# Start of the input projection: initial loads of x and w_in shared between two DMA issuers, the first two weight chunks taken in halves, warm-up matmuls and early transposes moved

A Trainium2 kernel in raw Bass, reviewed for correctness before it was run.

## The reference

~~~python
import jax, jax.numpy as jnp
from jax import lax
import numpy as np
D_MODEL = 2048
BATCH = 1
SEQ = 256
DEPTH = 1
CHUNK = 64
D_PLE = 256
FOX_HEAD_DIM = 64
FOX_WIDTH = D_MODEL // 2
FOX_HEADS = FOX_WIDTH // FOX_HEAD_DIM
Q_BLOCK = 128
SSD_HEAD_DIM = 64
SSD_WIDTH = D_MODEL // 2
SSD_HEADS = SSD_WIDTH // SSD_HEAD_DIM
SSD_GROUPS = 2
SSD_STATE = 128
SSD_CONV = 4
SSD_CONV_DIM = SSD_WIDTH + 2 * SSD_GROUPS * SSD_STATE
MIX_WIDTH = FOX_WIDTH + SSD_WIDTH
IN_SPLITS = [
    FOX_WIDTH,
    FOX_WIDTH,
    FOX_WIDTH,
    FOX_HEADS,
    SSD_WIDTH,
    SSD_GROUPS * SSD_STATE,
    SSD_GROUPS * SSD_STATE,
    SSD_WIDTH,
    SSD_HEADS,
]
IN_COLS = int(sum(IN_SPLITS))
D_FF = 5632
FFN_CONV = 3
EPS = 1e-6
kernel_name = "hybrid_fox_ssd_convffn_ple"
def rmsnorm(u, w):
    uf = u.astype(jnp.float32)
    y = uf * lax.rsqrt(jnp.mean(uf * uf, axis=-1, keepdims=True) + EPS)
    return (y * w.astype(jnp.float32)).astype(u.dtype)
def causal_dwconv(u, w, b):
    K = w.shape[0]
    S = u.shape[1]
    up = jnp.pad(u, ((0, 0), (K - 1, 0), (0, 0)))
    return sum(up[:, k:k + S] * w[k] for k in range(K)) + b
def fox_attention(q, k, v, f_logit, b_f):
    Bsz, S, _ = q.shape
    H, Dh = FOX_HEADS, FOX_HEAD_DIM
    scale = Dh ** -0.5
    qh = q.reshape(Bsz, S, H, Dh).transpose(0, 2, 1, 3).astype(jnp.float32)
    kh = k.reshape(Bsz, S, H, Dh).transpose(0, 2, 1, 3).astype(jnp.float32)
    vh = v.reshape(Bsz, S, H, Dh).transpose(0, 2, 1, 3).astype(jnp.float32)
    log_f = jax.nn.log_sigmoid(f_logit.astype(jnp.float32) + b_f.astype(jnp.float32))
    c = jnp.cumsum(log_f, axis=1).transpose(0, 2, 1)
    n_blk = S // Q_BLOCK
    q_blk = qh.reshape(Bsz, H, n_blk, Q_BLOCK, Dh).transpose(2, 0, 1, 3, 4)
    c_blk = c.reshape(Bsz, H, n_blk, Q_BLOCK).transpose(2, 0, 1, 3)
    k_pos = jnp.arange(S)
    def one_block(args):
        qb, cb, i = args
        s = jnp.einsum('bhqd,bhkd->bhqk', qb, kh) * scale
        s = s + cb[..., :, None] - c[..., None, :]
        q_pos = i * Q_BLOCK + jnp.arange(Q_BLOCK)
        mask = k_pos[None, :] <= q_pos[:, None]
        s = jnp.where(mask[None, None], s, -jnp.inf)
        pr = jax.nn.softmax(s, axis=-1)
        return jnp.einsum('bhqk,bhkd->bhqd', pr, vh)
    out = lax.map(one_block, (q_blk, c_blk, jnp.arange(n_blk)))
    out = out.transpose(1, 0, 3, 2, 4).reshape(Bsz, S, H * Dh)
    return out.astype(q.dtype)
def ssd_mixer(xs, Bm, Cm, z, dt_raw, conv_w, conv_b, dt_bias, A_log, D_skip, norm_w):
    Bsz, S, _ = xs.shape
    H, P, G, N, L = SSD_HEADS, SSD_HEAD_DIM, SSD_GROUPS, SSD_STATE, CHUNK
    nc = S // L
    xbc = jnp.concatenate([xs, Bm, Cm], axis=-1)
    xbc = jax.nn.silu(causal_dwconv(xbc, conv_w, conv_b))
    xs, Bm, Cm = jnp.split(xbc, [SSD_WIDTH, SSD_WIDTH + G * N], axis=-1)
    xc = xs.astype(jnp.float32).reshape(Bsz, nc, L, H, P)
    Bc = Bm.astype(jnp.float32).reshape(Bsz, nc, L, G, N)
    Cc = Cm.astype(jnp.float32).reshape(Bsz, nc, L, G, N)
    dt = jax.nn.softplus(dt_raw.astype(jnp.float32) + dt_bias.astype(jnp.float32))
    A = -jnp.exp(A_log.astype(jnp.float32))
    dtc = dt.reshape(Bsz, nc, L, H)
    a_cum = jnp.cumsum(dtc * A, axis=2)
    rep = H // G
    Bh = jnp.repeat(Bc, rep, axis=3)
    Ch = jnp.repeat(Cc, rep, axis=3)
    causal = jnp.tril(jnp.ones((L, L), dtype=bool))
    seg = a_cum[:, :, :, None, :] - a_cum[:, :, None, :, :]
    decay = jnp.exp(jnp.where(causal[None, None, :, :, None], seg, -jnp.inf))
    CB = jnp.einsum('bclgn,bcsgn->bcgls', Cc, Bc)
    CB = jnp.repeat(CB, rep, axis=2)
    y_diag = jnp.einsum('bchls,bclsh,bcsh,bcshp->bclhp', CB, decay, dtc, xc)
    decay_to_end = jnp.exp(a_cum[:, :, -1:, :] - a_cum)
    states = jnp.einsum('bcshn,bcsh,bcsh,bcshp->bchpn', Bh, decay_to_end, dtc, xc)
    chunk_decay = jnp.exp(a_cum[:, :, -1, :])
    def step(h, inp):
        st, dec = inp
        return h * dec[..., None, None] + st, h
    h0 = jnp.zeros((Bsz, H, P, N), jnp.float32)
    _, h_prev = lax.scan(step, h0, (states.transpose(1, 0, 2, 3, 4), chunk_decay.transpose(1, 0, 2)))
    h_prev = h_prev.transpose(1, 0, 2, 3, 4)
    y_off = jnp.einsum('bclhn,bchpn,bclh->bclhp', Ch, h_prev, jnp.exp(a_cum))
    y = y_diag + y_off + D_skip.astype(jnp.float32)[:, None] * xc
    y = y.reshape(Bsz, S, H * P)
    y = y * jax.nn.silu(z.astype(jnp.float32))
    return rmsnorm(y, norm_w).astype(xs.dtype)
def setup_inputs(seed: int = 0) -> dict:
    key = jax.random.key(seed)
    ks = jax.random.split(key, 24)
    f32 = jnp.float32
    def nrm(k, shape, scale):
        return jax.random.normal(k, shape, f32) * scale
    def gain(k, shape):
        return 1.0 + 0.05 * jax.random.normal(k, shape, f32)
    dt0 = jnp.exp(jax.random.uniform(ks[8], (DEPTH, SSD_HEADS), f32,
                                     np.log(1e-3).astype(np.float32), np.log(1e-1).astype(np.float32)))
    dt_bias = dt0 + jnp.log(-jnp.expm1(-dt0))
    return {
        "x": jax.random.normal(ks[0], (BATCH, SEQ, D_MODEL), f32),
        "p": jax.random.normal(ks[1], (DEPTH, BATCH, SEQ, D_PLE), f32),
        "mix_norm_w": gain(ks[2], (DEPTH, D_MODEL)),
        "w_in": nrm(ks[3], (DEPTH, D_MODEL, IN_COLS), D_MODEL ** -0.5),
        "fox_forget_bias": jax.random.uniform(ks[4], (DEPTH, FOX_HEADS), f32, 1.0, 4.0),
        "ssd_conv_w": nrm(ks[5], (DEPTH, SSD_CONV, SSD_CONV_DIM), SSD_CONV ** -0.5),
        "ssd_conv_b": nrm(ks[6], (DEPTH, SSD_CONV_DIM), 0.02),
        "ssd_dt_bias": dt_bias,
        "ssd_A_log": jnp.log(jax.random.uniform(ks[7], (DEPTH, SSD_HEADS), f32, 1.0, 16.0)),
        "ssd_D": gain(ks[9], (DEPTH, SSD_HEADS)),
        "ssd_norm_w": gain(ks[10], (DEPTH, SSD_WIDTH)),
        "w_out": nrm(ks[11], (DEPTH, MIX_WIDTH, D_MODEL), MIX_WIDTH ** -0.5),
        "ffn_norm_w": gain(ks[12], (DEPTH, D_MODEL)),
        "w_gate_up": nrm(ks[13], (DEPTH, D_MODEL, 2 * D_FF), D_MODEL ** -0.5),
        "ffn_conv_w": nrm(ks[14], (DEPTH, FFN_CONV, D_FF), FFN_CONV ** -0.5),
        "ffn_conv_b": nrm(ks[15], (DEPTH, D_FF), 0.02),
        "w_down": nrm(ks[16], (DEPTH, D_FF, D_MODEL), D_FF ** -0.5),
        "ple_norm_w": gain(ks[17], (DEPTH, D_MODEL)),
        "w_ple_gate": nrm(ks[18], (DEPTH, D_MODEL, D_MODEL), D_MODEL ** -0.5),
        "w_ple_proj": nrm(ks[19], (DEPTH, D_PLE, D_MODEL), D_PLE ** -0.5),
        "final_norm_w": gain(ks[20], (D_MODEL,)),
    }
def reference(x, p, mix_norm_w, w_in, fox_forget_bias, ssd_conv_w, ssd_conv_b, ssd_dt_bias,
              ssd_A_log, ssd_D, ssd_norm_w, w_out, ffn_norm_w, w_gate_up, ffn_conv_w,
              ffn_conv_b, w_down, ple_norm_w, w_ple_gate, w_ple_proj, final_norm_w):
    split_idx = [int(v) for v in np.cumsum(IN_SPLITS)[:-1]]
    for i in range(DEPTH):
        h = rmsnorm(x, mix_norm_w[i])
        u = h @ w_in[i]
        q, k, v, f_logit, xs, Bm, Cm, z, dt_raw = jnp.split(u, split_idx, axis=-1)
        y_fox = fox_attention(q, k, v, f_logit, fox_forget_bias[i])
        y_ssd = ssd_mixer(xs, Bm, Cm, z, dt_raw, ssd_conv_w[i], ssd_conv_b[i], ssd_dt_bias[i],
                          ssd_A_log[i], ssd_D[i], ssd_norm_w[i])
        x = x + jnp.concatenate([y_fox, y_ssd], axis=-1) @ w_out[i]
        h = rmsnorm(x, ffn_norm_w[i])
        g, up = jnp.split(h @ w_gate_up[i], [D_FF], axis=-1)
        g = causal_dwconv(g, ffn_conv_w[i], ffn_conv_b[i])
        x = x + (jax.nn.silu(g) * up) @ w_down[i]
        h = rmsnorm(x, ple_norm_w[i])
        gate = jax.nn.sigmoid(h @ w_ple_gate[i])
        x = x + gate * (p[i] @ w_ple_proj[i])
    return rmsnorm(x, final_norm_w)
_drawn_inputs = setup_inputs
def setup_inputs(seed=0):
    import zlib
    import numpy as np
    out = dict(_drawn_inputs(seed))
    spreads = {}
    factors = {'ssd_conv_b': 3.428, 'ffn_conv_b': 6.964, 'ple_norm_w': 8.0}
    for name, (base, spread) in spreads.items():
        noise = np.random.default_rng([zlib.crc32(name.encode()), seed]).standard_normal(out[name].shape)
        drawn = base * np.exp(spread * noise) if base else spread * noise
        out[name] = __import__('jax').numpy.asarray(drawn.astype(out[name].dtype))
    for name, factor in factors.items():
        out[name] = (out[name] * factor).astype(out[name].dtype)
    return out
~~~

## The kernel before

This version passed the check below.

Parts that the change does not touch are left out, as marked.

~~~python
from contextlib import ExitStack
import concourse.bass as bass
from concourse import mybir
F32 = mybir.dt.float32
F32R = mybir.dt.float32r
BF16 = mybir.dt.bfloat16
ALU = mybir.AluOpType
ACT = mybir.ActivationFunctionType
AX_X = mybir.AxisListType.X
P = 128
EPS = 1e-6
MASKED = -1e30
RING = 4
CHUNK = 1024
COLS = 512
MT = COLS // P
HALF = COLS // 2
CONV_STEPS = 7
GATE_STEPS = 8
Z_STEPS = 3
def build(nc, x, p, mix_norm_w, w_in, fox_forget_bias, ssd_conv_w, ssd_conv_b, ssd_dt_bias, ssd_A_log,
          ssd_D, ssd_norm_w, w_out, ffn_norm_w, w_gate_up, ffn_conv_w, ffn_conv_b, w_down, ple_norm_w,
          w_ple_gate, w_ple_proj, final_norm_w, out):
    _, T, D = x.shape
    TT = T // P
    KD = D // P
    DP = p.shape[3]
    H = fox_forget_bias.shape[1]
    W = ssd_norm_w.shape[1]
    HD = W // H
    WT = W // P
    CW = ssd_conv_w.shape[2]
    GN = (CW - W) // 2
    G = GN // P
    CT = CW // P
    F = ffn_conv_w.shape[2]
    FT = F // P
    KC = ssd_conv_w.shape[1]
    KF = ffn_conv_w.shape[1]
    assert T == 256 and TT == 2 and DP == 2 * P and HD == 64 and KC == 4 and KF == 3 and G == 2
    NU = F // (2 * P)
    KU = KD // 2
# ... lines 43 to 50 left out
    class Group:
        def __init__(self, name, view, col, operand, banks, chunks, by_token=False, cols=COLS):
            self.name, self.view, self.col, self.operand = name, view, col, operand
            self.banks, self.chunks, self.by_token, self.cols = banks, chunks, by_token, cols
            self.wide = cols < COLS
    SET_A, SET_B, SET_C, SET_D = (2, 3), (4, 5), (0, 1), (6, 7)
    KP = KD // 2
# ... lines 58 to 69 left out
    OUT_SETS, DOWN_SETS = (SET_B, SET_A, SET_C, SET_D), (SET_C, SET_A, SET_B, SET_D)
# ... lines 71 to 76 left out
    KDN = FT // 2
    NDN = D // COLS
    n_ple = n_down + NDN * KDN
    PROJ_AT = 6
    GATE_BANKS, PROJ_BANKS = (SET_C, SET_A), SET_B
    tail = []
    for i in range(NDN):
        pg = Group(f"pg{i}", wpg_v, COLS * i, "h", GATE_BANKS[i % 2], KP, by_token=True)
        tail += [(pg, c) for c in range(KP)]
        tail.insert(-(KP - PROJ_AT), (Group(f"pp{i}", wpp_v, COLS * i, "p", PROJ_BANKS, 1, by_token=True), 0))
    n_last = n_ple + (NDN - 1) * (KP + 1)
    assert n_ffn % RING == 0 and n_down % RING == 0 and n_ple % RING == 0 and NU % 2 == 0 and KU % RING == 0 and KDN % RING == 2
    X_PIECES = [(0, 1), (1, 2)] + [(a, a + 2) for a in range(2, KD // 2, 2)]
    def last_of(steps, base):
        return {g.name: base + i for i, (g, c) in enumerate(steps)}
    done = last_of(front, 0) | last_of(tail, n_ple)
    ctx = ExitStack()
    with ctx:
        def sb(name, shape, dt=F32):
            return ctx.enter_context(nc.sbuf_tensor(name, shape, dt))
        def sem(name):
            return ctx.enter_context(nc.semaphore(name))
        xtok = sb("xtok", [P, TT, D])
        h_parts = sb("h_parts", [P, KD, 2, T], F32R)
        hHi, hLo = h_parts[:, :, 0, :], h_parts[:, :, 1, :]
        w_raw = sb("w_raw", [P, RING, CHUNK])
# ... lines 103 to 117 left out
        top = [0]
        def at(name, shape, dt=F32, offset=None):
            size = 4 if dt != BF16 else 2
            for n in shape[1:]:
# ... lines 122 to 127 left out
        ROWS_AHEAD = 4
# ... lines 129 to 150 left out
        ssd_rows_dram = nc.dram_tensor("ssd_rows_dram", [H, 3 * P], F32)
        fox_rows_dram = nc.dram_tensor("fox_rows_dram", [H, T], F32)
# ... lines 153 to 190 left out
        ps = ctx.enter_context(nc.psum_tensor("ps", [P, 8, 512], F32))
        par_ffn, par_ple = (par[:, 0, i * KD:(i + 1) * KD] for i in range(2))
        o = 2 * KD
        par_ssdn, o = par[:, 0, o:o + WT], o + WT
        par_cb, o = par[:, 0, o:o + CT], o + CT
        par_fb = par[:, 0, o:o + FT]
        par_spans = (o + FT, KC * CT + FT, 2 * FT)
        assert max(par_spans) <= P
        par_cw = [par[:, 1, i * CT:(i + 1) * CT] for i in range(KC)]
        par_fw = [par[:, 1, KC * CT:KC * CT + FT], par[:, 2, 0:FT], par[:, 2, FT:2 * FT]]
        w_landed = [sem(f"w_landed{s}") for s in range(RING)]
        w_hi_made, w_lo_made, w_used = sem("w_hi_made"), sem("w_lo_made"), sem("w_used")
        first_landed, first_hi_made, first_lo_made = map(sem, ("first_landed", "first_hi_made", "first_lo_made"))
        gain_landed, gain_turned, gain_copied = sem("gain_landed"), sem("gain_turned"), sem("gain_copied")
        par_landed, p_landed = sem("par_landed"), sem("p_landed")
        tables_loaded, idle_in_made = sem("tables_loaded"), sem("idle_in_made")
        x_landed = [sem(f"x_landed{j}") for j in range(len(X_PIECES))]
        fd_landed, small_landed, alog_landed = sem("fd_landed"), sem("small_landed"), sem("alog_landed")
        pool_step, consts_made, masks_made = sem("pool_step"), sem("consts_made"), sem("masks_made")
        par_turned, par_copied, p_turned, p_hi_made, p_lo_made = map(
            sem, ("par_turned", "par_copied", "p_turned", "p_hi_made", "p_lo_made"))
        x_turned, x_new = sem("x_turned"), sem("x_new")
        h_hi_made, h_lo_made = sem("h_hi_made"), sem("h_lo_made")
        x_squared, x_summed, root_made, rms_col_made, rms_spread, rms_made = map(
            sem, ("x_squared", "x_summed", "root_made", "rms_col_made", "rms_spread", "rms_made"))
# ... lines 216 to 240 left out
        ffn_part, ffn_step, ffn_silu, ffn_act, ffn_hi, ffn_lo = map(
            sem, ("ffn_part", "ffn_step", "ffn_silu", "ffn_act", "ffn_hi", "ffn_lo"))
        ffn_out, ffn_gain, gain_fin_landed, stored = map(sem, ("ffn_out", "ffn_gain", "gain_fin_landed", "stored"))
        gate_first, ple_sig, ple_mul, out_added, out_squared, out_gained = map(
            sem, ("gate_first", "ple_sig", "ple_mul", "out_added", "out_squared", "out_gained"))
        out_sum_made, out_root_made, out_rms_made = map(sem, ("out_sum_made", "out_root_made", "out_rms_made"))
        out_final, out_final_act = sem("out_final"), sem("out_final_act")
        block = ctx.enter_context(nc.Block())
        def load_chunk(sp, n, src, q=0):
            if n >= RING:
                sp.wait_ge(w_lo_made, n + RING * q - RING + 1)
            sp.dma_start(w_raw[:, n % RING, :].rearrange("p (a c) -> p a c", a=src.shape[1]), src).then_inc(w_landed[n % RING], 16)
        def load_unit_chunk(sp, n, src, q=0):
            if n >= RING:
                sp.wait_ge(w_lo_made, n + RING * q - RING + 1)
            for a in range(2):
                sp.dma_start(w_raw[:, n % RING, a * COLS:(a + 1) * COLS].rearrange("p (b c) -> p b c", b=2),
                             src[:, a, :, :]).then_inc(w_landed[n % RING], 16)
        def landed(n, q):
            in_ffn = n_ffn <= n < n_down
            halves = min(max(n - n_ffn + RING, 0), n_down - n_ffn) // RING
            return w_landed[n % RING], 16 * (n // RING + 1 + halves + q * (2 if in_ffn else 1))
        def parts(n):
            if n_last <= n < n_last + KP - 1:
                return last_hi[:, n - n_last, :], last_lo[:, n - n_last, :]
            return w_hi[:, n % RING, :], w_lo[:, n % RING, :]
        def make_hi(act, n, q=0):
            act.wait_ge(*landed(n, q))
            if RING <= n < n_last:
                act.wait_ge(w_used, n + RING * q - RING + 1)
            elif n >= n_last + KP - 1:
                act.wait_ge(w_used, n_last)
            act.activation(parts(n)[0], w_raw[:, n % RING, :], ACT.Copy).then_inc(w_hi_made, 1)
        def make_lo(dve, n, q=0):
            dve.wait_ge(w_hi_made, n + RING * q + 1)
            hi, lo = parts(n)
            dve.tensor_tensor(lo, w_raw[:, n % RING, :], hi, ALU.subtract).then_inc(w_lo_made, 1)
        def chunk_of(g, c):
            k = CHUNK // g.cols
            return g.view[:, k * c:k * c + k, g.col:g.col + g.cols]
        def multiply_by_pass(pe, n, tiles, bank_of, hi_made, lo_made, turn=None):
            def one_pass(parts_, part):
                for i, k, m, start, stop in tiles:
# ... lines 284 to 288 left out
            top_k = max(k for _, k, _, _, _ in tiles)
            pe.wait_ge(*hi_made)
            pe.wait_ge(h_hi_made, top_k + 1)
            one_pass(w_hi, 0)
            pe.wait_ge(h_lo_made, top_k + 1)
            one_pass(w_hi, 1)
            if turn is not None:
                turn()
            pe.wait_ge(*lo_made)
            return one_pass(w_lo, 0)
        def multiply_wide(pe, n, both_of, bank_of, first, last, q=0):
            pe.wait_ge(w_lo_made, n + RING * q + 1)
            tiles = CHUNK // P
            for i in range(tiles):
# ... lines 303 to 307 left out
                mm = pe.matmul(ps[:, bank_of[m], :], hi, both.rearrange("p b t -> p (b t)"),
                               start=False, stop=last and k == tiles // len(bank_of) - 1, skip_group_check=True)
            return mm.then_inc(w_used, 1)
        def pair_tiles(first, last):
            return [(kk, m, first and kk == 0, last and kk == 1) for kk in range(2) for m in range(MT)]
        WIDE_BANKS = ((0, 1, 2, 3), (4, 5, 6, 7))
# ... lines 314 to 320 left out
        def multiply_group(pe, n, g, c, only=(0, 1)):
            opHi, opLo = {"h": (hHi, hLo), "mix": (mixHi, mixLo), "p": (pHi, pLo)}[g.operand]
            first, last = c == 0, c == g.chunks - 1
            if g.wide:
                return multiply_wide(pe, n, lambda k: h_parts[:, 4 * c + k, :, :], g.banks, first, last)
            pe.wait_ge(w_lo_made, n + 1)
            order = [(kk, t) for t in range(TT) for kk in range(2)] if last else [(kk, t) for kk in range(2) for t in range(TT)]
            for i, (kk, t) in enumerate(order):
# ... lines 329 to 338 left out
            if n < n_last or (last and only == (1,)):
                mm.then_inc(w_used, 1)
        evacuated = {"q0": (dve_evac, 1)} | {n: (part_added, i + 1) for i, n in enumerate(wide_names)}
        evacuated |= {f"v{i}": (v_lo_made, TT * (i + 1)) for i in range(2)}
        NORM = KD // 2
# ... lines 344 to 354 left out
        bank_user = {}
        def wait_banks(pe, name, banks):
            waits = {}
            for b in banks:
# ... lines 359 to 364 left out
        LEAD = 3
        TURN_AFTER = 2
# ... lines 367 to 437 left out
        SQUARE_X_AT = (4, 6)
        SPREAD1_AT = 4
        U_IN, U_TAPS, U_SILU, U_ACT, U_HI, U_LO = LEAD, LEAD + 1, LEAD + 2, LEAD + 3, LEAD + 4, LEAD + 4
        assert U_LO < KU
        GROUP = KP + 1
        SIG_AT, MUL_AT, ADD_AT, SQUARE_AT, GAIN_AT = (GROUP - 1 + LEAD + j for j in (0, 1, 4, 5, 6))
# ... lines 444 to 450 left out
        S_BANKS = (0, 1, 7)
        TURN_BANK, SPARE_BANK = 6, 7
        X_BANKS = (0, 1, 6, 7)
        XS_BANKS = (0, 1, 6, 7)
        groups = {g.name: g for g in in_groups + out_groups}
        s_bank = lambda h: S_BANKS[h % 3]
        @block.sync
        def _(sp):
            as_rows = lambda a: a.rearrange("(r p) -> r p", p=P)
            x_v = x[0].rearrange("(t p) n -> p t n", p=P)
            for j, (a, b) in enumerate(X_PIECES):
                cols = slice(2 * a * P, 2 * b * P)
                sp.dma_start(xtok[:, :, cols], x_v[:, :, cols]).then_inc(x_landed[j], 16)
                if j == 0:
                    sp.dma_start(w_raw[:, 0, 0:COLS], win_v[:, 0, front[0][0].col:front[0][0].col + COLS]).then_inc(first_landed, 16)
                    sp.dma_start(w_raw[:, 0, COLS:CHUNK], win_v[:, 1, front[0][0].col:front[0][0].col + COLS]).then_inc(w_landed[0], 16)
                elif j < RING:
                    load_chunk(sp, j, chunk_of(*front[j]))
            load_chunk(sp, RING, chunk_of(*front[RING]))
            load_chunk(sp, RING + 1, chunk_of(*front[RING + 1]))
            sp.dma_start(ptok[:, :, :], p[0, 0].rearrange("(t p) c -> p t c", p=P)).then_inc(p_landed, 16)
            sp.dma_start(bias_tok[:, 0:H], fox_forget_bias[0:1, :].to_broadcast([P, H])).then_inc(small_landed, 16)
            sp.dma_start(bias_tok[:, H:2 * H], ssd_dt_bias[0:1, :].to_broadcast([P, H])).then_inc(small_landed, 16)
            sp.dma_start(a_tok[:, H:2 * H], ssd_A_log[0:1, :].to_broadcast([P, H])).then_inc(alog_landed, 16)
            sp.dma_start(d_all[:, :], ssd_D[0:1, :].to_broadcast([P, H])).then_inc(small_landed, 16)
            load_chunk(sp, RING + 2, chunk_of(*front[RING + 2]))
            def param_rows(dst_tile, at_row, src, n):
                sp.dma_start(par_rows[at_row:at_row + n, dst_tile, :], as_rows(src)).then_inc(par_landed, 16)
# ... lines 479 to 515 left out
            for t in range(TT):
                for i in range(NDN // 2):
                    for finished, j in ((out_final, NDN // 2 + i), (out_final_act, i)):
                        sp.wait_ge(finished, t * (NDN // 2) + i + 1)
                        cols = slice(j * COLS, (j + 1) * COLS)
                        sp.dma_start(out_v[:, t, cols], xtok[:, t, cols]).then_inc(stored, 16)
            sp.wait_ge(stored, 16 * TT * NDN)
        @block.gpsimd
        def _(pool):
# ... lines 525 to 555 left out
            with nc.allow_non_contiguous_dma(reason="the forget and dt columns of w_in are 16 wide"):
                pool.wait_ge(w_lo_made, 3)
                pool.dma_start(w_fd[:, :, 0:H], win_v[:, :, c_f:c_f + H]).then_inc(fd_landed, 16)
                pool.dma_start(w_fd[:, :, H:2 * H], win_v[:, :, c_dt:c_dt + H]).then_inc(fd_landed, 16)
            pool.wait_ge(x_squared, TT)
            pool.wait_ge(p_turned, 1)
# ... lines 562 to 576 left out
            FERRIED_BEFORE = {ROWS_AHEAD: ("k0a", "k0b"), 7: ("q1a",), 10: ("q1b",), 13: ("k1a",), H: ("k1b",)}
# ... lines 578 to 602 left out
                link(pool.tensor_tensor(sq[:, :, :] if b > 0 else sumsq[:, :, :], pair, pair, ALU.mult))
                if b > 0:
                    linked()
                    link(pool.tensor_tensor(sumsq[:, :, :], sumsq[:, :, :], sq[:, :, :], ALU.add))
            linked()
            pool.tensor_tensor(sumsq[:, 0, :], sumsq[:, 0, :], sumsq[:, 1, :], ALU.add).then_inc(y_squared, 1)
        @block.tensor
        def _(pe):
            def keep_busy(times):
                for _ in range(times):
                    pe.matmul(ps[:, 5, :], idle_in[:, 0:P], idle_in[:, :], start=True, stop=True)
            pe.wait_ge(idle_in_made, 1)
            keep_busy(4)
            pe.wait_ge(consts_made, 4)
            pe.wait_ge(gain_landed, 16)
            pe.transpose(ps[:, 4, 0:KD], mix_rows[:, :], ident[0:KD, 0:KD]).then_inc(gain_turned, 1)
            def turn_x(b):
                for j, (first, _) in enumerate(X_PIECES):
                    if b == first:
                        pe.wait_ge(x_landed[j], 16)
                if b >= len(X_BANKS):
                    pe.wait_ge(h_lo_made, 2 * (b - len(X_BANKS)) + 2)
                for kk in range(2):
                    for t in range(TT):
                        k = 2 * b + kk
                        mm = pe.transpose(ps[:, X_BANKS[b % len(X_BANKS)], kk * T + t * P:kk * T + t * P + P],
                                          xtok[:, t, k * P:(k + 1) * P], ident[:, :])
                mm.then_inc(x_turned, 1)
            keep_busy(2)
            turn_x(0)
            keep_busy(4)
            def multiply_q0(c):
                g = front[c][0]
                tiles = [(i, 2 * c + kk, m, first, last) for i, (kk, m, first, last) in
                         enumerate(pair_tiles(c == 0, c == g.chunks - 1))]
                if c == 0:
                    multiply_by_pass(pe, 0, tiles[:MT], g.banks, (first_hi_made, 1), (first_lo_made, 1), lambda: turn_x(1))
                    multiply_by_pass(pe, 0, tiles[MT:], g.banks, (w_hi_made, 1), (w_lo_made, 1)).then_inc(w_used, 1)
                    return
                early = (None, 2, 4, 6)[c] if c < 4 else None
                multiply_by_pass(pe, c, tiles, g.banks, (w_hi_made, c + 1), (w_lo_made, c + 1),
                                 early and (lambda: turn_x(early))).then_inc(w_used, 1)
                if early:
                    turn_x(early + 1)
            def turn_par():
                pe.wait_ge(par_landed, 16 * 12)
                pe.wait_ge(h_lo_made, KD)
                for i, r in enumerate(par_spans):
                    mm = pe.transpose(ps[:, 1, i * P:i * P + r], par_rows[0:r, i, :], ident[0:r, 0:r])
                mm.then_inc(par_turned, 1)
            def turn_p():
                pe.wait_ge(p_landed, 16)
# ... lines 655 to 670 left out
            def stats0():
                turn_p()
                spread_rms(0, SPARE_BANK)
            def turn_columns(i, banks, new):
                pe.wait_ge(x_new, new)
                for m in range(MT):
# ... lines 677 to 720 left out
            STATE_ORDER = ((probT_hi, 2 * HD, 1), (probT_lo, HD, 1), (probT_lo, HD, 0), (probT_hi, 2 * HD, 0))
            VALUE_ORDER = ((probT_hi, 2 * HD, 0), (probT_hi, 2 * HD, 1), (probT_lo, HD, 1), (probT_lo, HD, 0))
# ... lines 723 to 879 left out
        def _(act):
            def copy(dst, src, scale=1.0):
                return act.activation(dst, src, ACT.Copy, scale=scale)
            def make_h(norm, k, gain):
                source, turn = turned_x(norm, k)
                act.wait_ge(x_turned, turn)
                copy(hHi[:, k, :], source, gain[:, k:k + 1]).then_inc(h_hi_made, 1)
            def square_columns(norm, i):
                for t in range(TT):
# ... lines 889 to 904 left out
            def leave_v(g):
                act.wait_ge(w_used, done[g.name] + 1)
                half = int(g.name[1])
                heads = slice(half * H // 2, (half + 1) * H // 2)
# ... lines 909 to 911 left out
            def leave_z(b):
                act.wait_ge(z_scaled, b + 1)
                tiles = zT[:, 2 * b:2 * b + 2, :]
                act.activation(tiles, tiles, ACT.Silu).then_inc(z_made, 1)
            def take_part(g):
                i = wide_names.index(g.name)
                act.wait_ge(w_used, done[g.name] + 1)
                if i >= 2:
                    act.wait_ge(*part_freed[wide_names[i - 2]])
                copy(part_of(g)[:, :, :], ps[:, g.banks[0]:g.banks[0] + 2, T:2 * T]).then_inc(part_made, 1)
            def conv_first_tap(u):
                act.wait_ge(conv_step, CONV_STEPS * u + 1)
# ... lines 924 to 935 left out
            def p_hi():
                act.wait_ge(p_turned, 1)
                copy(pHi[:, :, :], ps[:, 0, :]).then_inc(p_hi_made, 1)
            def stats0():
                p_hi()
            def square_x(t):
                for j in range(len(X_PIECES)):
                    act.wait_ge(x_landed[j], 16)
                if t > 0:
                    act.wait_ge(x_squared, t)
                act.activation(x_squares[:, :], xtok[:, t, :], ACT.Square, accum_out=x_sum[:, 0, t:t + 1]).then_inc(x_squared, 1)
            def fd():
                act.wait_ge(fd_step, Z_STEPS)
# ... lines 949 to 953 left out
            def fox(i):
                if 2 <= i < H + 2:
                    h = i - 2
                    act.wait_ge(prob_turned, h + 1)
                    if h >= 2:
                        act.wait_ge(o_ready, h - 1)
                    copy(probT_hi[:, h % 2, :], ps[:, TURN_BANK, 0:3 * P]).then_inc(prob_hi_made, 1)
                if i >= 3:
                    h = i - 3
                    act.wait_ge(o_ready, h + 1)
                    if h >= 2:
                        act.wait_ge(y_made, h - 1)
                    copy(y_part[:, h % 2, :], ps[HD:2 * HD, s_bank(h + 1), 0:T]).then_inc(y_part_made, 1)
                if i < H:
                    h = i
# ... lines 969 to 974 left out
            def ssd(i):
                if 1 <= i < H + 1:
                    h = i - 1
                    act.wait_ge(m_made, h + 1)
                    if h >= 2:
                        act.wait_ge(yo_ready, h - 1)
                    copy(mT_hi[:, h % 2, :], mT[:, h % 2, :]).then_inc(m_hi_made, 1)
                if i >= 2:
                    h = i - 2
                    act.wait_ge(yo_ready, h + 1)
                    if h >= 2:
                        act.wait_ge(y_summed, h - 1)
                    copy(y_part[:, h % 2, :], ps[HD:2 * HD, s_bank(h), 0:T]).then_inc(yo_part_made, 1)
                if i < H:
                    h = i
# ... lines 990 to 1000 left out
            def split_fox(b):
                act.wait_ge(y_made, H)
                copy(mixHi[:, 2 * b:2 * b + 2, :], y_foxT[:, 2 * b:2 * b + 2, :]).then_inc(mix_hi_made, 1)
            def gate_norm():
                act.wait_ge(y_sums_made, 1)
                act.activation(root[:, 0:T], ps[:, SPARE_BANK, 0:T], ACT.Sqrt, bias=eps[:, :], scale=1.0 / W).then_inc(y_root_made, 1)
            def split_ssd(b):
                act.wait_ge(y_normed, 2 * b + 2)
                copy(mixHi[:, WT + 2 * b:WT + 2 * b + 2, :], xsT[:, 2 * b:2 * b + 2, :]).then_inc(mix_hi_made, 1)
            def leave_out(i):
                square_columns(1, i)
            def turn_out(i):
                for k in range(MT * i, MT * (i + 1)):
                    make_h(1, k, par_ffn)
            def leave_down(g):
                square_columns(2, g)
            def turn_down(g):
                for k in range(MT * g, MT * (g + 1)):
                    make_h(2, k, par_ple)
            steps = dict(take_part=take_part, conv_first=conv_first_tap, leave_v=leave_v, leave_z=leave_z, stats0=stats0, fd=fd, fox=fox, ssd=ssd, turn_xs=turn_xs,
                         conv_silu=conv_silu, split_fox=split_fox, gate_norm=gate_norm, split_ssd=split_ssd, leave_out=leave_out, turn_out=turn_out)
            act.dma_start(mix_rows[:, :], mix_norm_w[0].rearrange("(r p) -> r p", p=P)).then_inc(gain_landed, 16)
            act.wait_ge(consts_made, 4)
            copy(root[:, 0:1], eps[:, :]).then_inc(tables_loaded, 1)
            act.wait_ge(gain_copied, 1)
            for n in range(len(front)):
                if n < NORM:
                    for k in (2 * n, 2 * n + 1):
                        make_h(0, k, par_mix)
                if n == 0:
                    act.wait_ge(first_landed, 16)
                    copy(w_hi[:, 0, 0:COLS], w_raw[:, 0, 0:COLS]).then_inc(first_hi_made, 1)
                    act.wait_ge(w_landed[0], 16)
                    copy(w_hi[:, 0, COLS:CHUNK], w_raw[:, 0, COLS:CHUNK]).then_inc(w_hi_made, 1)
                else:
                    make_hi(act, n)
                if n in SQUARE_X_AT:
                    square_x(SQUARE_X_AT.index(n))
                if n == NORM - 1:
                    root_x(0)
                    act.wait_ge(fd_landed, 32)
                    copy(w_fd_parts[:, :, 0:2 * H], w_fd[:, :, :]).then_inc(wfd_hi_made, 1)
                run(act_after, n, steps)
            def ffn_unit_part(u, half, unit_end):
                act.wait_ge(w_used, unit_end)
                act.wait_ge(ffn_out, u + 1)
                for part, a in ((sumsq, 0), (sq, 2)):
                    b = WIDE_BANKS[half][a]
                    copy(part[:, :, :], ps[:, b:b + 2, T:2 * T]).then_inc(ffn_part, 1)
            def ffn_unit_silu(u):
                act.wait_ge(ffn_step, u * GATE_STEPS + GATE_STEPS)
                act.activation(silu_g[:, :, :], gate_out[:, :, :], ACT.Silu).then_inc(ffn_silu, 1)
            def ffn_unit_hi(u):
                act.wait_ge(ffn_act, u + 1)
                dst = actHi[:, 2 * u:2 * u + 2, :] if isinstance(u, int) else actHi[:, bass.ds(u * 2, 2), :]
                copy(dst, gate_out[:, :, :]).then_inc(ffn_hi, 1)
            def ffn_steps(k, u, half, unit_end):
                if k == U_IN:
# ... lines 1059 to 1095 left out
            def ple_sigmoid(i, only=(0, 1)):
                for t in only:
# ... lines 1098 to 1100 left out
                    else:
                        act.wait_ge(w_used, n_ple + GROUP * (i + 1) if i < NDN - 1 else n_last + 1)
                    if i > 0:
                        act.wait_ge(ple_mul, TT * (i - 1) + t + 1)
# ... lines 1105 to 1126 left out
            for t in range(TT):
# ... lines 1128 to 1135 left out
                for i in range(NDN // 2):
                    piece = xtok[:, t, i * COLS:(i + 1) * COLS]
                    copy(piece, piece, out_rms[:, t:t + 1]).then_inc(out_final_act, 1)
                if t == 0:
                    act.activation(unread[:, :], eps[:, :], ACT.Sigmoid).then_inc(tables_loaded, 1)
        @block.vector
        def _(dve):
            def make_h(norm, k, gain):
                dve.wait_ge(h_hi_made, norm * KD + k // 2 * 2 + 2)
                dve.scalar_tensor_tensor(hLo[:, k, :], turned_x(norm, k)[0], gain[:, k:k + 1], hHi[:, k, :],
                                         ALU.mult, ALU.subtract).then_inc(h_lo_made, 1)
            def add_columns(i, banks):
                for t in range(TT):
                    cols = xtok[:, t, i * COLS:(i + 1) * COLS]
                    dve.tensor_tensor(cols, ps[:, banks[t], :], cols, ALU.add).then_inc(x_new, 1)
            def sum_columns(norm):
                dve.wait_ge(x_squared, TT + NDN * TT * norm)
# ... lines 1153 to 1254 left out
            def make_row(attention):
                c = cum[:, :]
                if not attention:
# ... lines 1258 to 1263 left out
                    dve.tensor_copy(ssd_rows[:, 0:P], c[:, 0:P]).then_inc(ssd_rows_made, 1)
                    dve.tensor_scalar(ssd_rows[:, P:T], c[:, P:T], c[:, P - 1:P], None, ALU.add).then_inc(ssd_rows_made, 1)
                    dve.tensor_copy(ssd_rows[:, T:3 * P], c[:, P:T]).then_inc(ssd_rows_made, 1)
                    return
                dve.tensor_scalar(fox_rows[:, :], c, -1.0, None, ALU.mult).then_inc(fox_rows_made, 1)
            def cums():
                dve.wait_ge(cum_turned, 1)
# ... lines 1271 to 1276 left out
            def leave_v(g):
                half = int(g.name[1])
                heads = slice(half * H // 2, (half + 1) * H // 2)
                for t in range(TT):
                    dve.wait_ge(v_hi_made, TT * half + t + 1)
                    dve.scalar_tensor_tensor(v_parts[:, t, heads, HD:2 * HD], ps[:, g.banks[t], :].rearrange("p (h d) -> p h d", d=HD),
                                             rms_col[:, t:t + 1], v_parts[:, t, heads, 0:HD],
                                             ALU.mult, ALU.subtract).then_inc(v_lo_made, 1)
            def fox(i):
                if i < H:
# ... lines 1287 to 1303 left out
                if 2 <= i < H + 2:
                    h = i - 2
                    dve.wait_ge(prob_hi_made, h + 1)
                    dve.tensor_tensor(probT_lo[:, h % 2, :], ps[:, TURN_BANK, 0:3 * P], probT_hi[:, h % 2, :],
                                      ALU.subtract).then_inc(prob_lo_made, 1)
                if i >= 3:
                    h = i - 3
# ... lines 1311 to 1314 left out
            def ssd(i):
                if 1 <= i < H + 1:
                    h = i - 1
                    dve.wait_ge(m_hi_made, h + 1)
                    dve.tensor_tensor(mT_lo[:, h % 2, :], mT[:, h % 2, :], mT_hi[:, h % 2, :], ALU.subtract).then_inc(m_lo_made, 1)
                if i >= 2:
                    h = i - 2
# ... lines 1322 to 1337 left out
            def turn_xs(half):
# ... lines 1339 to 1350 left out
                for t in range(TT):
                    dve.wait_ge(xdt_hi_made, TT * half + t + 1)
                    dve.tensor_tensor(xdt_parts[:, t, heads, HD:2 * HD], by_head(xdt[:, t, cols]), xdt_parts[:, t, heads, 0:HD],
                                      ALU.subtract).then_inc(xdt_lo_made, 1)
            def split_fox(b):
                dve.wait_ge(mix_hi_made, b + 1)
                dve.tensor_tensor(mixLo[:, 2 * b:2 * b + 2, :], y_foxT[:, 2 * b:2 * b + 2, :], mixHi[:, 2 * b:2 * b + 2, :],
                                  ALU.subtract).then_inc(mix_lo_made, 1)
            def gate_mul(b):
                dve.wait_ge(ys_made, WT)
                dve.wait_ge(z_made, b + 1)
                tiles = slice(2 * b, 2 * b + 2)
                dve.tensor_tensor(xsT[:, tiles, :], xsT[:, tiles, :], zT[:, tiles, :], ALU.mult).then_inc(gated, 1)
            def gate_norm():
                dve.wait_ge(y_root_made, 1)
# ... lines 1366 to 1371 left out
            def split_ssd(b):
                dve.wait_ge(mix_hi_made, WT // 2 + b + 1)
                dve.tensor_tensor(mixLo[:, WT + 2 * b:WT + 2 * b + 2, :], xsT[:, 2 * b:2 * b + 2, :],
                                  mixHi[:, WT + 2 * b:WT + 2 * b + 2, :], ALU.subtract).then_inc(mix_lo_made, 1)
            def leave_out(i):
                dve.wait_ge(w_used, done[f"o{i}"] + 1)
                add_columns(i, OUT_SETS[i])
            def turn_out(i):
                for k in range(MT * i, MT * (i + 1)):
                    make_h(1, k, par_ffn)
            def leave_down(g):
                dve.wait_ge(w_used, n_down + (g + 1) * KDN)
                add_columns(g, DOWN_SETS[g])
            def turn_down(g):
# ... lines 1386 to 1391 left out
                ins.then_inc(par_copied, 1)
            steps = dict(leave_q0=leave_q0, take_part=take_part, turn_par=turn_par, stats0=stats0, fd=fd, logits=logits, softplus=softplus,
                         cumulate=cumulate, make_row=make_row,
                         cums=cums, cb=cb, conv_taps=conv_taps, fox=fox, ssd=ssd, turn_xs=turn_xs,
                         leave_v=leave_v, split_fox=split_fox, gate_mul=gate_mul, gate_norm=gate_norm,
                         scale_ssd=scale_ssd, split_ssd=split_ssd,
                         leave_out=leave_out, turn_out=turn_out)
            dve.memset(idle_in[:, :], 0.0).then_inc(idle_in_made, 1)
            dve.wait_ge(gain_turned, 1)
            dve.tensor_copy(par_mix[:, :], ps[:, 4, 0:KD]).then_inc(gain_copied, 1)
            dve.wait_ge(gain_copied, 1)
            for n in range(len(front)):
                if n < NORM:
                    for k in (2 * n, 2 * n + 1):
                        make_h(0, k, par_mix)
                if n == 0:
                    dve.wait_ge(first_hi_made, 1)
                    dve.tensor_tensor(w_lo[:, 0, 0:COLS], w_raw[:, 0, 0:COLS], w_hi[:, 0, 0:COLS], ALU.subtract).then_inc(first_lo_made, 1)
                    dve.wait_ge(w_hi_made, 1)
                    dve.tensor_tensor(w_lo[:, 0, COLS:CHUNK], w_raw[:, 0, COLS:CHUNK], w_hi[:, 0, COLS:CHUNK],
                                      ALU.subtract).then_inc(w_lo_made, 1)
                else:
                    make_lo(dve, n)
                if n == NORM:
                    invert_root(0)
                    dve.wait_ge(wfd_hi_made, 1)
                    dve.tensor_tensor(w_fd_parts[:, :, 2 * H:4 * H], w_fd[:, :, :], w_fd_parts[:, :, 0:2 * H],
                                      ALU.subtract).then_inc(wfd_lo_made, 1)
                run(dve_after, n, steps)
            def ffn_unit_conv(u, half, b):
                reg = not isinstance(u, int)
                ch = lambda t, e: t[:, bass.ds(u * 2 + e, 1)] if reg else t[:, 2 * u + e:2 * u + e + 1]
                base = u * GATE_STEPS
                buf = gate_in[:, b, :, :]
                banks = WIDE_BANKS[half]
# ... lines 1427 to 1446 left out
            def ffn_unit_act(u, half):
                banks = WIDE_BANKS[half]
                dve.wait_ge(ffn_part, u * 2 + 2)
                dve.tensor_tensor(up[:, :, :], ps[:, banks[2]:banks[2] + 2, 0:T], sq[:, :, :], ALU.add).then_inc(ffn_out, 1)
                dve.wait_ge(ffn_silu, u + 1)
                dve.tensor_tensor(silu_g[:, :, :], silu_g[:, :, :], rms[:, :, :], ALU.mult).then_inc(ffn_gain, 1)
# ... lines 1453 to 1455 left out
            def ffn_unit_lo(u):
                dve.wait_ge(ffn_hi, u + 1)
                sl = slice(2 * u, 2 * u + 2) if isinstance(u, int) else bass.ds(u * 2, 2)
                dve.tensor_tensor(actLo[:, sl, :], gate_out[:, :, :], actHi[:, sl, :], ALU.subtract).then_inc(ffn_lo, 1)
            def ffn_steps(k, u, half, unit_end):
                if k == U_IN:
                    dve.wait_ge(w_used, unit_end)
                    ffn_unit_conv(u, half, half)
                if k == U_TAPS:
# ... lines 1465 to 1511 left out
            def ple_add(i, t):
                dve.wait_ge(ple_mul, TT * i + t + 1)
                cols = xtok[:, t, i * COLS:(i + 1) * COLS]
                dve.tensor_tensor(cols, cols, gate_x[:, t, :], ALU.add).then_inc(out_added, 1)
            def ple_gain(i, t):
                dve.wait_ge(out_squared, TT * i + t + 1)
                if i + t == 0:
                    dve.wait_ge(gain_fin_landed, 16)
                cols = xtok[:, t, i * COLS:(i + 1) * COLS]
                dve.tensor_tensor(cols, cols, gain_fin[:, i * COLS:(i + 1) * COLS], ALU.mult).then_inc(out_gained, 1)
            for n in range(len(tail)):
                make_lo(dve, n_ple + n)
# ... lines 1524 to 1552 left out
_INS = ["x", "p", "mix_norm_w", "w_in", "fox_forget_bias", "ssd_conv_w", "ssd_conv_b", "ssd_dt_bias", "ssd_A_log",
        "ssd_D", "ssd_norm_w", "w_out", "ffn_norm_w", "w_gate_up", "ffn_conv_w", "ffn_conv_b", "w_down",
        "ple_norm_w", "w_ple_gate", "w_ple_proj", "final_norm_w"]
def kernel(**inputs):
# ... lines 1557 to 1561 left out
    for name in _INS:
        a = np.ascontiguousarray(inputs[name])
        arrays[f"in_{name}"] = a
        args.append(nc.dram_tensor(f"in_{name}", a.shape, mybir.dt.from_np(a.dtype), kind="ExternalInput").ap())
    out = nc.dram_tensor("out_x", arrays["in_x"].shape, F32, kind="ExternalOutput").ap()
# ... lines 1567 to 1570 left out
~~~

## The change

The change aims to start the first projection group sooner. ScalarE issues the second and third x pieces, so the sync queue reaches the w_in chunks earlier. Chunks 0 and 1 are each loaded, split into hi and lo, and multiplied in two halves, so TensorE can begin on half a chunk. The idle matmuls and the x transposes are rearranged around this, and ScalarE splits weights before `make_h` for chunk 0's first half and for chunk 2.

~~~diff
--- before.py
+++ after.py
@@ -86,8 +86,9 @@
         tail.insert(-(KP - PROJ_AT), (Group(f"pp{i}", wpp_v, COLS * i, "p", PROJ_BANKS, 1, by_token=True), 0))
     n_last = n_ple + (NDN - 1) * (KP + 1)
     assert n_ffn % RING == 0 and n_down % RING == 0 and n_ple % RING == 0 and NU % 2 == 0 and KU % RING == 0 and KDN % RING == 2
     X_PIECES = [(0, 1), (1, 2)] + [(a, a + 2) for a in range(2, KD // 2, 2)]
+    X_BY_ACT = (1, 2)
     def last_of(steps, base):
         return {g.name: base + i for i, (g, c) in enumerate(steps)}
     done = last_of(front, 0) | last_of(tail, n_ple)
     ctx = ExitStack()
@@ -199,9 +200,10 @@
         par_cw = [par[:, 1, i * CT:(i + 1) * CT] for i in range(KC)]
         par_fw = [par[:, 1, KC * CT:KC * CT + FT], par[:, 2, 0:FT], par[:, 2, FT:2 * FT]]
         w_landed = [sem(f"w_landed{s}") for s in range(RING)]
         w_hi_made, w_lo_made, w_used = sem("w_hi_made"), sem("w_lo_made"), sem("w_used")
-        first_landed, first_hi_made, first_lo_made = map(sem, ("first_landed", "first_hi_made", "first_lo_made"))
+        first_landed = [sem(f"first_landed{n}") for n in range(2)]
+        first_hi_made, first_lo_made = sem("first_hi_made"), sem("first_lo_made")
         gain_landed, gain_turned, gain_copied = sem("gain_landed"), sem("gain_turned"), sem("gain_copied")
         par_landed, p_landed = sem("par_landed"), sem("p_landed")
         tables_loaded, idle_in_made = sem("tables_loaded"), sem("idle_in_made")
         x_landed = [sem(f"x_landed{j}") for j in range(len(X_PIECES))]
@@ -249,8 +251,14 @@
         def load_chunk(sp, n, src, q=0):
             if n >= RING:
                 sp.wait_ge(w_lo_made, n + RING * q - RING + 1)
             sp.dma_start(w_raw[:, n % RING, :].rearrange("p (a c) -> p a c", a=src.shape[1]), src).then_inc(w_landed[n % RING], 16)
+        HALVED = 2
+        w_halves = (slice(0, COLS), slice(COLS, CHUNK))
+        def load_halves(sp, n):
+            col = front[n][0].col
+            for kk, signal in enumerate((first_landed[n], w_landed[n])):
+                sp.dma_start(w_raw[:, n, w_halves[kk]], win_v[:, 2 * n + kk, col:col + COLS]).then_inc(signal, 16)
         def load_unit_chunk(sp, n, src, q=0):
             if n >= RING:
                 sp.wait_ge(w_lo_made, n + RING * q - RING + 1)
             for a in range(2):
@@ -459,12 +467,12 @@
             as_rows = lambda a: a.rearrange("(r p) -> r p", p=P)
             x_v = x[0].rearrange("(t p) n -> p t n", p=P)
             for j, (a, b) in enumerate(X_PIECES):
                 cols = slice(2 * a * P, 2 * b * P)
-                sp.dma_start(xtok[:, :, cols], x_v[:, :, cols]).then_inc(x_landed[j], 16)
-                if j == 0:
-                    sp.dma_start(w_raw[:, 0, 0:COLS], win_v[:, 0, front[0][0].col:front[0][0].col + COLS]).then_inc(first_landed, 16)
-                    sp.dma_start(w_raw[:, 0, COLS:CHUNK], win_v[:, 1, front[0][0].col:front[0][0].col + COLS]).then_inc(w_landed[0], 16)
+                if j not in X_BY_ACT:
+                    sp.dma_start(xtok[:, :, cols], x_v[:, :, cols]).then_inc(x_landed[j], 16)
+                if j < HALVED:
+                    load_halves(sp, j)
                 elif j < RING:
                     load_chunk(sp, j, chunk_of(*front[j]))
             load_chunk(sp, RING, chunk_of(*front[RING]))
             load_chunk(sp, RING + 1, chunk_of(*front[RING + 1]))
@@ -611,9 +619,9 @@
             def keep_busy(times):
                 for _ in range(times):
                     pe.matmul(ps[:, 5, :], idle_in[:, 0:P], idle_in[:, :], start=True, stop=True)
             pe.wait_ge(idle_in_made, 1)
-            keep_busy(4)
+            keep_busy(6)
             pe.wait_ge(consts_made, 4)
             pe.wait_ge(gain_landed, 16)
             pe.transpose(ps[:, 4, 0:KD], mix_rows[:, :], ident[0:KD, 0:KD]).then_inc(gain_turned, 1)
             def turn_x(b):
@@ -627,20 +635,25 @@
                         k = 2 * b + kk
                         mm = pe.transpose(ps[:, X_BANKS[b % len(X_BANKS)], kk * T + t * P:kk * T + t * P + P],
                                           xtok[:, t, k * P:(k + 1) * P], ident[:, :])
                 mm.then_inc(x_turned, 1)
+            keep_busy(1)
+            turn_x(0)
             keep_busy(2)
-            turn_x(0)
-            keep_busy(4)
             def multiply_q0(c):
                 g = front[c][0]
                 tiles = [(i, 2 * c + kk, m, first, last) for i, (kk, m, first, last) in
                          enumerate(pair_tiles(c == 0, c == g.chunks - 1))]
-                if c == 0:
-                    multiply_by_pass(pe, 0, tiles[:MT], g.banks, (first_hi_made, 1), (first_lo_made, 1), lambda: turn_x(1))
-                    multiply_by_pass(pe, 0, tiles[MT:], g.banks, (w_hi_made, 1), (w_lo_made, 1)).then_inc(w_used, 1)
+                early = (None, None, 4, 6)[c] if c < 4 else None
+                if c < HALVED:
+                    multiply_by_pass(pe, c, tiles[:MT], g.banks, (first_hi_made, c + 1), (first_lo_made, c + 1))
+                    if c == 0:
+                        turn_x(1)
+                    multiply_by_pass(pe, c, tiles[MT:], g.banks, (w_hi_made, c + 1), (w_lo_made, c + 1),
+                                     (lambda: turn_x(2)) if c == 1 else None).then_inc(w_used, 1)
+                    if c == 1:
+                        turn_x(3)
                     return
-                early = (None, 2, 4, 6)[c] if c < 4 else None
                 multiply_by_pass(pe, c, tiles, g.banks, (w_hi_made, c + 1), (w_lo_made, c + 1),
                                  early and (lambda: turn_x(early))).then_inc(w_used, 1)
                 if early:
                     turn_x(early + 1)
@@ -1019,22 +1032,35 @@
                     make_h(2, k, par_ple)
             steps = dict(take_part=take_part, conv_first=conv_first_tap, leave_v=leave_v, leave_z=leave_z, stats0=stats0, fd=fd, fox=fox, ssd=ssd, turn_xs=turn_xs,
                          conv_silu=conv_silu, split_fox=split_fox, gate_norm=gate_norm, split_ssd=split_ssd, leave_out=leave_out, turn_out=turn_out)
             act.dma_start(mix_rows[:, :], mix_norm_w[0].rearrange("(r p) -> r p", p=P)).then_inc(gain_landed, 16)
+            x_v = x[0].rearrange("(t p) n -> p t n", p=P)
+            for j in X_BY_ACT:
+                cols = slice(2 * X_PIECES[j][0] * P, 2 * X_PIECES[j][1] * P)
+                act.dma_start(xtok[:, :, cols], x_v[:, :, cols]).then_inc(x_landed[j], 16)
             act.wait_ge(consts_made, 4)
             copy(root[:, 0:1], eps[:, :]).then_inc(tables_loaded, 1)
             act.wait_ge(gain_copied, 1)
             for n in range(len(front)):
-                if n < NORM:
-                    for k in (2 * n, 2 * n + 1):
-                        make_h(0, k, par_mix)
-                if n == 0:
-                    act.wait_ge(first_landed, 16)
-                    copy(w_hi[:, 0, 0:COLS], w_raw[:, 0, 0:COLS]).then_inc(first_hi_made, 1)
-                    act.wait_ge(w_landed[0], 16)
-                    copy(w_hi[:, 0, COLS:CHUNK], w_raw[:, 0, COLS:CHUNK]).then_inc(w_hi_made, 1)
+                if n < HALVED:
+                    if n > 0:
+                        make_h(0, 2 * n, par_mix)
+                        make_h(0, 2 * n + 1, par_mix)
+                    act.wait_ge(first_landed[n], 16)
+                    copy(w_hi[:, n, w_halves[0]], w_raw[:, n, w_halves[0]]).then_inc(first_hi_made, 1)
+                    if n == 0:
+                        make_h(0, 0, par_mix)
+                        make_h(0, 1, par_mix)
+                    act.wait_ge(w_landed[n], 16)
+                    copy(w_hi[:, n, w_halves[1]], w_raw[:, n, w_halves[1]]).then_inc(w_hi_made, 1)
                 else:
+                    if n != HALVED and n < NORM:
+                        make_h(0, 2 * n, par_mix)
+                        make_h(0, 2 * n + 1, par_mix)
                     make_hi(act, n)
+                    if n == HALVED:
+                        make_h(0, 2 * n, par_mix)
+                        make_h(0, 2 * n + 1, par_mix)
                 if n in SQUARE_X_AT:
                     square_x(SQUARE_X_AT.index(n))
                 if n == NORM - 1:
                     root_x(0)
@@ -1400,18 +1426,18 @@
             dve.wait_ge(gain_turned, 1)
             dve.tensor_copy(par_mix[:, :], ps[:, 4, 0:KD]).then_inc(gain_copied, 1)
             dve.wait_ge(gain_copied, 1)
             for n in range(len(front)):
-                if n < NORM:
-                    for k in (2 * n, 2 * n + 1):
-                        make_h(0, k, par_mix)
-                if n == 0:
-                    dve.wait_ge(first_hi_made, 1)
-                    dve.tensor_tensor(w_lo[:, 0, 0:COLS], w_raw[:, 0, 0:COLS], w_hi[:, 0, 0:COLS], ALU.subtract).then_inc(first_lo_made, 1)
-                    dve.wait_ge(w_hi_made, 1)
-                    dve.tensor_tensor(w_lo[:, 0, COLS:CHUNK], w_raw[:, 0, COLS:CHUNK], w_hi[:, 0, COLS:CHUNK],
-                                      ALU.subtract).then_inc(w_lo_made, 1)
+                if n < HALVED:
+                    for kk, (hi_made, lo_made) in enumerate(((first_hi_made, first_lo_made), (w_hi_made, w_lo_made))):
+                        make_h(0, 2 * n + kk, par_mix)
+                        dve.wait_ge(hi_made, n + 1)
+                        half = w_halves[kk]
+                        dve.tensor_tensor(w_lo[:, n, half], w_raw[:, n, half], w_hi[:, n, half], ALU.subtract).then_inc(lo_made, 1)
                 else:
+                    if n < NORM:
+                        for k in (2 * n, 2 * n + 1):
+                            make_h(0, k, par_mix)
                     make_lo(dve, n)
                 if n == NORM:
                     invert_root(0)
                     dve.wait_ge(wfd_hi_made, 1)
~~~

## The check

The check is the build for the chip, then a run in the instruction-level simulator with its race detector on. The run must end, and the outputs must be finite and agree with the reference within bounds. The ways it can end:

A. it passes
B. a data race: two accesses to the same memory (SBUF, PSUM or DRAM) that nothing orders, a PSUM bank conflict among them
C. a semaphore race: a wait that different increments can meet, or an increment or clear that is not ordered with a wait and can change what the wait sees
D. deadlock or hang: instructions wait on each other for ever, whether the build finds the cycle, the simulator stops, or the run times out
E. NaN or inf turns up in an output or on the way
F. wrong values: finite, but they differ from the reference by more than the check allows
G. a read of memory that was never written or still holds another tile's data, or an access out of bounds
H. the build refuses the kernel: no space, an operand or instruction that the hardware rules do not allow, or a check of the builder such as low-precision accumulation
I. the chip stops the program with an error

## The review, before the run

Sizes: KD = 16, NORM = 8, RING = 4, MT = 4. X_PIECES has five entries, with first blocks 0, 1, 2, 4 and 6.

**Deadlock, the largest risk because three engines were reordered.**
- TensorE runs `turn_x(0)`, then half 0 of chunk 0. That half needs `first_hi_made` 1, `h_hi_made` 1, `h_lo_made` 1 and `first_lo_made` 1.
- ScalarE makes `first_hi_made` after `first_landed[0]`, behind its opening waits for `consts_made` and `gain_copied`. It then makes h for k = 0 and 1, which needs only `turn_x(0)`.
- VectorE's k = 0 waits for `h_hi_made` 2, which is reached. Nothing here needs `turn_x(1)`.
- TensorE then runs `turn_x(1)`. Half 1 needs `w_hi_made` 1, `h_lo_made` 2 and `w_lo_made` 1, all independent of later TensorE work.
- Chunk 1 half 0 has top_k = 2 and waits for h counts of 3. ScalarE's k = 2 and 3 need two turns, which are done. Half 1 waits for 4, and `turn_x(2)` and `turn_x(3)` follow.
- At n = 2 ScalarE does `make_hi` before h 4 and 5, and those need three turns. At n = 3 it needs four turns. TensorE has issued each before it waits on the result. No cycle.

**Counts.**
- `first_hi_made` and `first_lo_made` each rise twice, on one engine each. TensorE waits for c+1, VectorE for n+1.
- `w_landed[1]` gets 16 from the second half only. `landed(5, 0)` asks for 32, which chunk 5 supplies. `first_landed[n]` has one increment of 16.
- For the `front` chunks `w_hi_made`, `w_lo_made` and `w_used` still rise once per chunk. The only `then_inc(w_used, 1)` of c < HALVED is on the second half.

**Weight ring reuse.**
- Chunk 5 overwrites `w_raw` slot 1 after `w_lo_made` 2. That follows VectorE's reads of both halves, and ScalarE's through `w_hi_made`. ScalarE waited on both landing semaphores, so the earlier DMA writes are ordered too.
- `w_hi` slot 1 is rewritten after `w_used` 2, and `w_lo` after the `w_hi_made` that follows. Slot 0 already used this pattern.

**PSUM.**
- The x transposes use banks 0, 1, 6 and 7. VectorE's `make_h` waits until ScalarE has finished both k of a pair, so the two do not read one bank together. Splitting VectorE's pair around `w_lo` keeps that wait.
- `turn_x(4)` rewrites bank 0 after `h_lo_made` 2, and `turn_x(5)` rewrites bank 1 after 4. VectorE increments in k order, so both hold.
- The gain transpose is in bank 4 and the idle matmuls are in bank 5. If q0 accumulates in bank 4, VectorE's `par_mix` copy must come first. `first_hi_made` now precedes `make_h`, but it still follows `act.wait_ge(gain_copied, 1)`, so the order holds.
- Chunk 0 passes the same tile lists as before, so its start flags are unchanged. Chunk 1 has start and stop False on every tile. A skill page (PSUM) says that a `first_mm` matmul clears the accumulate bits only in the bank it writes, and the interleaved transposes use other banks.

**x loads.**
- Sync issues pieces 0, 3 and 4, and ScalarE issues 1 and 2. The columns are disjoint and each piece has its own semaphore. `turn_x` waits at blocks 0, 1, 2, 4 and 6; block 3 follows block 2 on the same engine. `square_x` still waits for all five.
- A skill page (DMA: Bandwidth & Descriptors) says that completion is not ordered between DMAs. No wait here assumes such an order.
- ScalarE issues its DMAs before its first wait, so they cannot be held up.

**Indices and shapes.**
- `win_v[:, 2 * n + kk, col:col + COLS]` gives rows 0 and 1, then 2 and 3, matching `chunk_of` for q0. Tiles carry their own i, so `tiles[MT:]` addresses columns 512 to 1023.
- h is made once for every k: n = 0, 1, 2 (after `make_hi`) and 3 to 7.
- One more semaphore is taken, and that is unlikely to matter.

**Numerics.** The products are the same, with only the order of sums in chunk 1 changed. Idle matmuls read a memset buffer.

Least trusted place: ScalarE's new order of weight halves against `make_h`, because it carries the x turn dependencies. They close.

A 93%, B 2%, C 1%, D 2%, E 0.3%, F 0.7%, G 0.3%, H 0.6%, I 0.1%.
Forecast: A.

## The result

The version passed the check.

## An earlier try

An earlier version of this change failed with a semaphore race:

~~~text
SemaphoreRace: Activation (I-5878) waits for semaphore $107 first_landed >= 16, which can be met by SP (I-117) (incremented it to 16) and also by SP (I-119) (incremented it to 32): on hardware the wait may pass after either.
~~~

From that version to this one:

~~~diff
--- before.py
+++ after.py
@@ -195,19 +195,20 @@
         par_ssdn, o = par[:, 0, o:o + WT], o + WT
         par_cb, o = par[:, 0, o:o + CT], o + CT
         par_fb = par[:, 0, o:o + FT]
         par_spans = (o + FT, KC * CT + FT, 2 * FT)
         assert max(par_spans) <= P
         par_cw = [par[:, 1, i * CT:(i + 1) * CT] for i in range(KC)]
         par_fw = [par[:, 1, KC * CT:KC * CT + FT], par[:, 2, 0:FT], par[:, 2, FT:2 * FT]]
         w_landed = [sem(f"w_landed{s}") for s in range(RING)]
         w_hi_made, w_lo_made, w_used = sem("w_hi_made"), sem("w_lo_made"), sem("w_used")
-        first_landed, first_hi_made, first_lo_made = map(sem, ("first_landed", "first_hi_made", "first_lo_made"))
+        first_landed = [sem(f"first_landed{n}") for n in range(2)]
+        first_hi_made, first_lo_made = sem("first_hi_made"), sem("first_lo_made")
         gain_landed, gain_turned, gain_copied = sem("gain_landed"), sem("gain_turned"), sem("gain_copied")
         par_landed, p_landed = sem("par_landed"), sem("p_landed")
         tables_loaded, idle_in_made = sem("tables_loaded"), sem("idle_in_made")
         x_landed = [sem(f"x_landed{j}") for j in range(len(X_PIECES))]
         fd_landed, small_landed, alog_landed = sem("fd_landed"), sem("small_landed"), sem("alog_landed")
         pool_step, consts_made, masks_made = sem("pool_step"), sem("consts_made"), sem("masks_made")
         par_turned, par_copied, p_turned, p_hi_made, p_lo_made = map(
             sem, ("par_turned", "par_copied", "p_turned", "p_hi_made", "p_lo_made"))
         x_turned, x_new = sem("x_turned"), sem("x_new")
@@ -249,19 +250,19 @@
         block = ctx.enter_context(nc.Block())
         def load_chunk(sp, n, src, q=0):
             if n >= RING:
                 sp.wait_ge(w_lo_made, n + RING * q - RING + 1)
             sp.dma_start(w_raw[:, n % RING, :].rearrange("p (a c) -> p a c", a=src.shape[1]), src).then_inc(w_landed[n % RING], 16)
         HALVED = 2
         w_halves = (slice(0, COLS), slice(COLS, CHUNK))
         def load_halves(sp, n):
             col = front[n][0].col
-            for kk, signal in enumerate((first_landed, w_landed[n])):
+            for kk, signal in enumerate((first_landed[n], w_landed[n])):
                 sp.dma_start(w_raw[:, n, w_halves[kk]], win_v[:, 2 * n + kk, col:col + COLS]).then_inc(signal, 16)
         def load_unit_chunk(sp, n, src, q=0):
             if n >= RING:
                 sp.wait_ge(w_lo_made, n + RING * q - RING + 1)
             for a in range(2):
                 sp.dma_start(w_raw[:, n % RING, a * COLS:(a + 1) * COLS].rearrange("p (b c) -> p b c", b=2),
                              src[:, a, :, :]).then_inc(w_landed[n % RING], 16)
         def landed(n, q):
             in_ffn = n_ffn <= n < n_down
@@ -1038,19 +1039,19 @@
                 act.dma_start(xtok[:, :, cols], x_v[:, :, cols]).then_inc(x_landed[j], 16)
             act.wait_ge(consts_made, 4)
             copy(root[:, 0:1], eps[:, :]).then_inc(tables_loaded, 1)
             act.wait_ge(gain_copied, 1)
             for n in range(len(front)):
                 if n < HALVED:
                     if n > 0:
                         make_h(0, 2 * n, par_mix)
                         make_h(0, 2 * n + 1, par_mix)
-                    act.wait_ge(first_landed, 16 * (n + 1))
+                    act.wait_ge(first_landed[n], 16)
                     copy(w_hi[:, n, w_halves[0]], w_raw[:, n, w_halves[0]]).then_inc(first_hi_made, 1)
                     if n == 0:
                         make_h(0, 0, par_mix)
                         make_h(0, 1, par_mix)
                     act.wait_ge(w_landed[n], 16)
                     copy(w_hi[:, n, w_halves[1]], w_raw[:, n, w_halves[1]]).then_inc(w_hi_made, 1)
                 else:
                     if n != HALVED and n < NORM:
                         make_h(0, 2 * n, par_mix)
~~~

## Why

The earlier try decides one point. It differs from this version, as shown, only in the semaphore for the first halves. There, `load_halves` raised one `first_landed` by 16 for chunk 0 and again for chunk 1, and ScalarE waited with `act.wait_ge(first_landed, 16 * (n + 1))`.

Both loads come from the sync queue, with no wait shown between them. The detector said that the wait for 16 "can be met by SP (I-117) (incremented it to 16) and also by SP (I-119) (incremented it to 32)". The semaphore has exactly two increments, so the first is chunk 0's half and the second chunk 1's.

The queue's order does not help. By the skill page on DMA bandwidth and descriptors, a DMA's 16 arrives from several engines that finish separately. With two loads in flight, a count of 16 can be made of parts of both. ScalarE could then copy `w_raw[:, 0, 0:COLS]` before all of it had landed.

The cure is `first_landed = [sem(f"first_landed{n}") for n in range(2)]` with `act.wait_ge(first_landed[n], 16)`. Each semaphore now counts one load.

`w_landed[1]` is also raised twice early on, by chunk 1's second half and by chunk 5. These are never in flight together. Chunk 5 waits in `load_chunk` for `w_lo_made` 5 - 4 + 1 = 2. VectorE reaches 2 only after `w_hi_made` 2, which ScalarE makes after `act.wait_ge(w_landed[n], 16)` at n = 1.

`first_hi_made` and `first_lo_made` are shared by both halved chunks. Each is raised by one compute engine in its own order, and the detector accepted them.

The remaining points rest on reading, and on the pass of the whole.

- **Progress.** TensorE issues `turn_x(1)` between the two halves of chunk 0. At n = 1 ScalarE runs `make_h` for k = 2 and 3, then the copy that raises `first_hi_made` to 2. With `turn_x(1)` after chunk 1's first half, TensorE would wait for that copy while ScalarE waited for the turn: a deadlock (not run). At n = 2 ScalarE splits the weights before k = 4 and 5. Their turn, `turn_x(2)`, is issued in chunk 1's second half, before chunk 2's waits.
- **Pairs in one bank.** VectorE's `make_h` waits for `norm * KD + k // 2 * 2 + 2`. For k = 0 it already waits for both of ScalarE's reads of the pair. A wait for k + 1 would let the two engines read one bank together (not run).
- **Counts per chunk.** Only the second half carries `.then_inc(w_used, 1)`. One per half would run ahead of `act.wait_ge(w_used, n + RING * q - RING + 1)`, and a `w_hi` slot could be rewritten while still being read (not run).
- **x pieces.** Sync skips `X_BY_ACT`, ScalarE issues pieces 1 and 2, and each piece has its own `x_landed[j]`. ScalarE issues them before its first wait.

The evidence does not settle whether the start became faster, as no timing is shown. The body of `turned_x`, most of that of `one_pass` and the banks of q0 are left out above, so those steps are inferred from their callers. No run isolates the moved transposes or the reordered `make_h`.

## On a chip

The pass does not show that the loads start sooner on a chip: the skill page on DMA bandwidth and descriptors says that DMAs issued from SP and ACT share the same 16 engines, so a second issuer saves only issue time. That the order holds on a chip rests on the code, where each first-half load has a semaphore of its own; no chip run is shown.

## The review in hindsight

The forecast was right. The step that mattered most, in light of the earlier try, was "`first_landed[n]` has one increment of 16". That is the property the failed version lacked.

The review used it only as a count that adds up. It did not say that the two first-half loads can be in flight together, so that one semaphore waited on at 16 and then 32 would be a race even though its totals match.

For `w_landed[1]` it gave both the values, 16 then 32, and the order that keeps the two loads apart: chunk 5 waits for `w_lo_made` 2, which follows ScalarE's wait on the first. The traces of the turns, the `w_used` count and the pair wait agree with the printed code and with the pass.

It named ScalarE's new order as the least trusted place. The one failure shown, that of the earlier try, was in a landing semaphore; the review's 1% for C was given to this version, which does not share that semaphore.

## What to carry to other kernels

When a load is split, or moved so that two DMAs can be in flight at once, give each its own semaphore wherever one is waited on without the other. Totals that match are not enough, since a wait for 16 can be met by parts of both loads, even from one queue. Where a semaphore serves a second load and the first is waited on without it, check that this load's issue waits for something that follows a wait for the first's full count, as slot 1 of the weight ring does here.
